# A change to a kernel

A Trainium2 kernel in Tile. Each change is traced through the code before it is run; then its result is given, and at the end why.

## The inputs

From the reference program:

~~~python
D_MODEL = 1024
BATCH = 1
SEQ = 256
DEPTH = 2
GRID_W = 64
CTX_LEN = 256
N_MIXERS = 3
N_LAYERS_A = (DEPTH + 2) // N_MIXERS
N_LAYERS_B = (DEPTH + 1) // N_MIXERS
N_LAYERS_C = DEPTH // N_MIXERS
N_MOD = 6
HEAD_DIM = 64
N_HEADS = D_MODEL // (2 * HEAD_DIM)
V_HEAD_DIM = 2 * HEAD_DIM
Q_BLOCK = 128
ROPE_THETA = 10000.0
D_FF = 4 * D_MODEL
HYENA_EMB_DIM = 33
HYENA_FILTER_ORDER = 64
HYENA_SHORT_WIDTH = 3
HYENA_DECAY_TARGET = 1e-2
HYENA_FAST_DECAY_PCT = 0.3
HYENA_SLOW_DECAY_PCT = 1.5
CONV_WIDTH = 31
NORM_EPS = 1e-6
LN_EPS = 1e-5
DEPTH_2 = 1
MIX = D_MODEL // 2
GM_CHUNK = 128
GM_GROUPS = 4
GM_GW = MIX // GM_GROUPS
CONV_WIDTH_2 = 4
LRU_BLOCKS = 8
LRU_BW = MIX // LRU_BLOCKS
LRU_C = 8.0
N_HEADS_2 = 8
HEAD_DIM_2 = MIX // N_HEADS_2
N_KV = 2
HPG = N_HEADS_2 // N_KV
CMP_LEN = 32
CMP_STRIDE = 16
SLC_LEN = 64
SLC_TOPN = 8
WIN = 512
NSA_Q = N_HEADS_2 * HEAD_DIM_2
NSA_KV = N_KV * HEAD_DIM_2
POOL_WINDOWS = (2, 4, 8, 16)
POOL_GROUPS = len(POOL_WINDOWS)
EPS = 1e-6
def setup_inputs(seed=0):
    out = dict(first_inputs(seed))
    for name, value in second_inputs(seed + 1).items():
        if name != "x":
            out[name + "_2"] = value
    return out
def setup_inputs(seed=0):
    import zlib
    import numpy as np
    out = dict(_drawn_inputs(seed))
    spreads = {}
    factors = {'hy_b_short': 2.827,
     'hy_b_out': 29.431,
     'gm_norm_g_2': 32.541,
     'gm_b_2': 27.744,
     'lru_ba_2': 64.0,
     'lru_bx_2': 51.35,
     'cmp_pe_2': 59.614,
     'pool_scale_2': 22.033,
     'router_b_group_2': 56.104,
     'router_b_expert_2': 42.949,
     'final_norm_g_2': 8.366,
     'attn_subln': 3.244,
     'hy_b_in': 4.776,
     'conv_b_2': 6.045,
     'lru_wa_2': 3.603,
     'norm2_g_2': 8.0}
    for name, (base, spread) in spreads.items():
        noise = np.random.default_rng([zlib.crc32(name.encode()), seed]).standard_normal(out[name].shape)
        drawn = base * np.exp(spread * noise) if base else spread * noise
        out[name] = jnp.asarray(drawn.astype(out[name].dtype))
    for name, factor in factors.items():
        out[name] = (out[name] * factor).astype(out[name].dtype)
    return out
~~~

## The kernel

This version passes the check below. Parts that the changes do not touch are left out, as marked.

~~~python
import math
from contextlib import ExitStack, nullcontext
from functools import partial
from itertools import chain, cycle
import numpy as np
import concourse.bass as bass
import concourse.tile as tile
from concourse import mybir
from concourse._compat import with_exitstack
F32 = mybir.dt.float32
F32R = mybir.dt.float32r
BF16 = mybir.dt.bfloat16
# ... lines 13 to 15 left out
AX = mybir.AxisListType
PSUM = bass.MemoryType.PSUM
D = 1024
S = 256
# ... lines 20 to 26 stand in the diff
    f64 = np.float64
    p = np.arange(128)
    t = np.arange(256)
    out = {}
# ... lines 31 to 38 left out
    th = 2 * np.pi / 512 * (k + 0.5)
    fwd = np.outer(t, th)
# ... lines 41 to 56 left out
    out["iota"] = np.broadcast_to(np.arange(1, 65)[None, :], (128, 64))
# ... lines 58 to 72 left out
    ww = (np.float32(2.0 * math.pi) * t.astype(np.float32) / np.float32(256)).astype(np.float32)
# ... lines 74 to 83 left out
    cols, at = [], {}
# ... lines 85 to 87 left out
        at[name] = (o, v.shape[1])
# ... lines 89 to 92 left out
class Scratch:
    def __init__(self, t, names):
        self.t, self.at = t, {n: [2 * i, 2 * i + 1] for i, n in enumerate(names)}
    def tile(self, shape, dtype, name):
        i = self.at[name].pop(0)
        self.at[name].append(i)
        return self.t[:, i * 512:i * 512 + 512]
class Kernel:
    def __init__(self, ctx, tc, a, cst, out, dbg=None):
        self.tc, self.nc, self.a, self.cst, self.out = tc, tc.nc, a, cst, out
        self.dbg = dbg or {}
        P = lambda name, bufs, **kw: ctx.enter_context(tc.tile_pool(name=name, bufs=bufs, **kw))
        self.cp = P("cp", 1)
        self.sp = P("sp", 4)
        self.raw_st = ExitStack()
        self.rawp = self.raw_st.enter_context(self.pool("rawp", 3, side="right"))
        self.half_st = ExitStack()
        self.hip = self.half_st.enter_context(self.pool("hip", 5))
        self.lop = self.half_st.enter_context(self.pool("lop", 5))
        self.acc = P("acc", 4, space=PSUM)
        self.psp = P("psp", 4, space=PSUM)
# ... lines 114 to 118 left out
    def pool(self, name, bufs=1, side=None):
        return self.tc.tile_pool(name=name, bufs=bufs, reuse_waits="tile", side=side)
    def ps(self):
        return self.psp.tile([128, 512], F32, name="ps")
    def ps2(self):
        return self.acc.tile([128, 512], F32, name="acc")
# ... lines 125 to 129 left out
        t = (pool or self.cp).tile([128, n], F32, name="c_" + name)
        (eng or self.nc.scalar).dma_start(t[0:p, :], self.cst[0:p, o:o + n])
        return t
    def bcast(self, ap1d_off, tensor, n):
# ... lines 134 to 141 stand in the diff
            v = v.rearrange("p (a b) -> p a b", a=src.shape[1])
        self.nc.sync.dma_start(v, src)
        return t
    def split(self, hi, lo, src, scale=None, pin=lambda ins: ins):
        nc = self.nc
        if scale is None:
            pin(nc.scalar.activation(hi, src, AF.Copy))
            pin(nc.vector.tensor_sub(lo, src, hi.bitcast(F32)))
        else:
            nc.scalar.activation(hi, src, AF.Copy, scale=scale)
            nc.vector.scalar_tensor_tensor(lo, src, scale, hi.bitcast(F32), op0=ALU.mult, op1=ALU.subtract)
    def weight_parts(self, src, by, raw=None):
        raw = self.raw(src) if raw is None else raw
        a, b = src.shape[1], src.shape[2]
        rv = raw.rearrange("p (a b) -> p a b", a=a)
        def half(h, pin=lambda ins: ins):
            hi = self.hip.tile([128, 1024], F32R, name="whi")
            lo = self.lop.tile([128, 1024], F32R, name="wlo")
# ... lines 160 to 166 left out
            self.split(hv, lv, v, pin=pin)
            return hv, lv
        return [partial(half, h) for h in range(2)]
    def weight(self, src, by, raw=None):
        return [f() for f in self.weight_parts(src, by, raw)]
    def mm3(self, out, lh, ll, rh, rl, start, stop, **kw):
        m = self.nc.tensor.matmul
        m(out, lh, rh, start=start, stop=False, **kw)
        m(out, lh, rl, start=False, stop=False, **kw)
        m(out, ll, rh, start=False, stop=stop, **kw)
    def small(self, n, name, p=128):
        return self.sp.tile([128, n], F32, name=name)
    def rstd(self, ss, n, name, scale=1.0 / D, eps=1e-6):
        r = self.small(n, name + "_r")
        self.nc.gpsimd.tensor_scalar(r, ss, scale, eps, op0=ALU.mult, op1=ALU.add)
        q = self.small(n, name + "_q")
        self.nc.gpsimd.tensor_tensor(q, r, self.mhalf[:, 0:n], op=ALU.pow)
        return q
    def evac(self, out, src):
        self.nc.scalar.activation(out, src, AF.Copy)
# ... lines 187 to 191 left out
    def setup(self):
# ... lines 193 to 197 left out
        ident = cp.tile([128, 128], F32, name="ident")
        nc.gpsimd.memset(ident, 1.0)
        nc.gpsimd.affine_select(ident, ident, pattern=[[1, 128]], base=0, channel_multiplier=-1,
                                compare_op=ALU.is_equal, fill=0.0)
# ... lines 202 to 214 left out
        self.ident = ident
        self.ones = cp.tile([128, 128], F32, name="ones")
# ... lines 217 to 220 left out
        th = cp.tile([16, 128], F32, name="cth")
        nc.scalar.activation(th, rc, AF.Tanh, scale=0.5)
        nc.vector.scalar_tensor_tensor(th, th, 1.0, rc, op0=ALU.add, op1=ALU.mult)
        nc.vector.tensor_scalar(th, th, 0.5, None, op0=ALU.mult)
        self.k0 = cp.tile([128, 128], F32, name="k0")
        self.k1 = cp.tile([128, 128], F32, name="k1")
        self.k2 = cp.tile([128, 128], F32, name="k2")
        pt = self.ps()
# ... lines 229 to 253 left out
    def mod_first(self, pool):
        nc, a = self.nc, self.a
        w = a["w_mod"][0].rearrange("(k p) n -> p k n", p=128)
        ps = [self.ps() for _ in range(3)]
        am = [pool.tile([128, 512], F32, name=f"am{i}") for i in range(2)]
        for kc in range(8):
            raw = self.raw(w[:, kc, 0:2048])
# ... lines 261 to 271 left out
        pt = self.ps()
# ... lines 273 to 280 left out
        pt = self.ps()
# ... lines 282 to 297 left out
    def mod_gen(self, l, j, gain=None, gate=None):
        nc, a = self.nc, self.a
        acc = self.gp.tile([128, D], F32, name="macc")
# ... lines 301 to 304 left out
            g = self.gp.tile([128, D], F32, name="gate")
            nc.sync.dma_start(g, self.bcast(l * D, gate, D))
        for k2 in range(4):
            raw = self.raw(w[:, 2 * k2:2 * k2 + 2, j * D:j * D + D])
# ... lines 309 to 352 left out
        for _ in range(n):
# ... lines 354 to 357 left out
        for _ in gen:
# ... lines 359 to 369 left out
    def norm_u(self, src, t, G, sh, hi, lo, col=0):
# ... lines 371 to 373 left out
    def norm_steps(self, src, t, G, sh, hi, lo, bank, pin, col=0):
# ... lines 375 to 377 left out
        def sq():
            junk = tr.tile([128, D], BF16, name="junku", bufs=2)
            ss = self.small(2, "ss")
# ... lines 381 to 387 left out
        def turn():
# ... lines 389 to 418 left out
    def passage(self, carry, G, sh, hi, lo, srcs, early):
        nc, tr, h = self.nc, self.tr, self.h
        acc, gate = carry
        halves = [x for s in srcs for x in self.weight_parts(s, "k")]
        ww = [x() for x in halves[:early]]
        pin = self.tc.keep_in_program_order
        ps, yg, r = {}, {}, {}
# ... lines 426 to 429 left out
        def post(t):
            junk = tr.tile([128, D], BF16, name="junk", bufs=2)
            yg[t] = tr.tile([128, D], F32, name="yg", bufs=2)
            ss = self.small(2, "ssp")
            for b in range(2):
                c = 1 - b
                pin(nc.scalar.activation(junk[:, b * 512:b * 512 + 512], acc[t][b], AF.Square, scale=1.0 / 32,
                                         accum_out=ss[:, b:b + 1]))
# ... lines 438 to 441 left out
        def cols(t, i):
            ts = slice(t * 128, t * 128 + 128)
            if i == 0:
                ps[t] = self.ps2()
            for kc in range(8):
                wh, wl = ww[2 * i + kc // 4]
                self.mm3(ps[t][:, i * 256:i * 256 + 256], hi[:, kc, ts], lo[:, kc, ts], wh[:, kc % 4, :], wl[:, kc % 4, :],
                         start=(i == 0 and kc == 0), stop=(kc == 7), skip_group_check=True)
# ... lines 450 to 458 left out
    def units(self, acc, us, first=False, last=False, tmajor=False, ts=(0, 1), hs=(0, 1)):
        order = [(i, t) for t in ts for i in range(len(us))] if tmajor else [(i, t) for i in range(len(us)) for t in ts]
        for i, t in order:
            hi, lo, wh, wl = us[i]
            cs = slice(t * 128, t * 128 + 128)
            for h in hs:
                ds = slice(h * 512, h * 512 + 512)
                self.mm3(acc[t][h], hi[:, cs], lo[:, cs], wh[:, ds], wl[:, ds],
                         start=(first and i == 0), stop=(last and i == len(us) - 1))
# ... lines 468 to 470 left out
    def proj_t(self, ps, w, hi, lo, cols=slice(0, 256)):
# ... lines 472 to 656 left out
        acc = self.new_acc()
# ... lines 658 to 665 left out
        gate = self.bg_until(0, 2)
        self.units(acc, self.unit2(oT[3], wo[:, 6:8, :]), last=True, tmajor=True)
        return acc, gate
    def mlp(self, l, carry, kfp=None):
# ... lines 670 to 672 left out
        with self.pool(f"mlp{l}", 2) as pool:
# ... lines 674 to 701 left out
            def stage_first():
                pair = [[pool.tile([128, 2, 256], F32R, name=n, bufs=3) for n in ("hhi", "hlo")] for _ in range(2)]
                turns = []
                for t, ps in enumerate(cols):
# ... lines 706 to 709 left out
                    def turn(t=t, s=s):
# ... lines 711 to 734 left out
            us = stage_out(14) + stage_out(15)
            gate = self.bg_until(l, 5)
# ... lines 737 to 744 left out
    def filters(self, pool, kf):
        nc, a, tc = self.nc, self.a, self.tc
        k2 = self.k2
# ... lines 748 to 752 left out
        wo = self.rawp.tile([128, 2048], F32, name="raw")
# ... lines 754 to 757 left out
        for i in range(3):
# ... lines 759 to 767 left out
            mid = float(np.float32(np.floor((2 * math.pi - hi_) * 2 ** 21) / 2 ** 21))
# ... lines 769 to 780 left out
        draw = self.rawp.tile([128, 2048], F32, name="raw")
# ... lines 782 to 784 left out
        for half in range(2):
            hf = pool.tile([128, 2, 512], F32, name="hf")
# ... lines 787 to 818 left out
    def hyena(self, carry, kf):
        nc, a = self.nc, self.a
        k1 = self.k1
        w = a["hy_w_in"][0].rearrange("(k p) n -> p k n", p=128)
        wo = a["hy_w_out"][0].rearrange("(k p) n -> p k n", p=128)
        with ExitStack() as st:
# ... lines 825 to 831 left out
            cols = self.passage(carry, self.bg_until(1, 1), self.mod[1, 0], uhi, ulo,
                                [w[:, :, part * D:part * D + 256] for part in (1, 2)], 1)
            self.dump("h1", self.h)
            dp = st.enter_context(self.pool("hyd"))
            tabs = {}
            def table(name):
                thi = dp.tile([128, 2, 2, 256], F32R, name=name + "hi")
                tlo = dp.tile([128, 2, 2, 256], F32R, name=name + "lo")
# ... lines 840 to 861 left out
            def vx(half):
                for c2 in range(2):
# ... lines 864 to 871 left out
                    def turn(zs=zs, cs=slice(c2 * 256, c2 * 256 + 256)):
# ... lines 873 to 879 left out
                    if cc == 0:
# ... lines 881 to 885 left out
                        def first(sb=sb, conv=conv, turn=turn):
# ... lines 887 to 897 left out
                    for part in (1, 2):
                        ww = self.weight(srcs[part - 1], "c")
# ... lines 900 to 906 left out
            def x0s(c2):
                ww = self.weight(w[:, :, c2 * 256:c2 * 256 + 256], "c")
# ... lines 909 to 914 left out
            def dft(half, m, y=None):
                thi, tlo = tabs["dft"]
# ... lines 917 to 935 left out
            def idft(half, y):
                thi, tlo = tabs["idft"]
                yh, yl = y
                res = []
                for c2 in range(2):
# ... lines 941 to 955 left out
                    res.append((cc, (hi, lo)))
# ... lines 957 to 971 left out
            acc = self.new_acc()
            for t in range(2):
                for h in range(2):
                    nc.tensor.matmul(acc[t][h], self.ones[32 * h:32 * h + 1, :], brow[32 * h:32 * h + 1, :],
                                     start=True, stop=False)
            for cc, pair in r0:
                self.units(acc, self.unit2(pair, wo[:, cc:cc + 2, :]))
            us = []
            for cc, pair in idft(1, y1):
                us += self.unit2(pair, wo[:, cc:cc + 2, :])
            self.units(acc, us, last=True, tmajor=True)
            gate = self.bg_until(1, 2)
        self.open_tr()
        return acc, gate
    def hybrid(self, carry):
        nc, a = self.nc, self.a
        k2 = self.k2
# ... lines 989 to 991 left out
        with ExitStack() as st:
            pool = st.enter_context(self.pool("hb"))
            uhi, ulo = [self.up.tile([128, 8, 256], F32R, name="raw", bufs=2) for _ in range(2)]
            vps = self.passage(carry, k2[:, 0:8], None, uhi, ulo, [w[:, :, c:c + 256] for c in (512, 768)], 1)
            self.dump("h3", self.h)
# ... lines 997 to 1003 stand in the diff
            s_gm = ExitStack()
            gmp = s_gm.enter_context(self.pool("gm"))
            gm = self.gmlp(gmp, wp, ys[0], vps)
            next(gm)
            s_pl = ExitStack()
            plp = s_pl.enter_context(self.pool("pl"))
            plw = s_pl.enter_context(self.pool("plw", 2))
            pl = self.pool_mixer(plp, plw, ys[3])
            s_nsa = ExitStack()
            np_ = s_nsa.enter_context(self.pool("nsa", side="right"))
            nw = s_nsa.enter_context(self.pool("nsaw", 2, side="right"))
            qT, kv = self.nsa_in(np_)
            nsa = self.side(self.nsa(np_, nw, ys[2], qT, kv))
# ... lines 1017 to 1022 left out
            mp = s_mg.enter_context(self.pool("mg"))
            mg = mp.tile([128, 4, 512], F32, name="merged")
            s_lru = ExitStack()
            lp = s_lru.enter_context(self.pool("lru"))
            lw = s_lru.enter_context(self.pool("lruw", 2))
            lru = self.lru(lp, lw, ys[1])
            for n, b in enumerate((3, 0, 1, 2)):
                if b == 1:
# ... lines 1031 to 1034 left out
                    self.pre = self.raw_st.enter_context(self.pool("pre", NPRE, side="right"))
                for dp in range(4):
                    ps = self.hproj(3864 + b * D + dp * 256)
                    th = mp.tile([128, 512], F32, name="mgth", bufs=2)
                    nc.scalar.activation(th, ps, AF.Tanh, scale=0.5)
                    if dp % 2 == 0:
                        wbr = self.weight(wb[b][:, :, dp * 256:dp * 256 + 512], "c")
                    if n >= 2:
                        self.moe_prefetch(PRE[n - 2][dp])
                    pb = self.ps()
                    yh, yl = ys[b]
                    wh, wl = wbr[dp % 2]
                    for i in range(2):
                        for k in range(4):
                            cs = slice(i * 128, i * 128 + 128)
                            self.mm3(pb[:, i * 256:i * 256 + 256], wh[:, k, cs], wl[:, k, cs],
                                     yh[:, k, :], yl[:, k, :], start=(k == 0), stop=(k == 3))
                    self.tick()
                    if n == 0:
                        nc.vector.scalar_tensor_tensor(mg[:, dp], th, 1.0, pb, op0=ALU.add, op1=ALU.mult)
                    else:
                        nc.vector.scalar_tensor_tensor(th, th, 1.0, pb, op0=ALU.add, op1=ALU.mult)
                        nc.vector.tensor_add(mg[:, dp], mg[:, dp], th)
                    if n == 3:
                        mh, ml = (y[:, 2 * (dp % 2):2 * (dp % 2) + 2, :] for y in ys[3])
# ... lines 1060 to 1074 stand in the diff
                junk = mp.tile([128, 512], F32, name="mgth", bufs=2)
                self.units(acc, us, last=True, ts=(t,), hs=(h,))
                for f in todo:
                    f()
                todo = self.router_in(acc[t][h], t, h, hT, junk)
# ... lines 1080 to 1082 left out
        return acc
    def hproj(self, col):
        w, uhi, ulo = self.hb
        ww = self.weight(w[:, :, col:col + 256], "c")
        ps = self.ps()
        for i in range(2):
            self.proj_t(ps[:, i * 256:i * 256 + 256], ww[i], uhi, ulo)
            self.tick()
        return ps
    def gelu2(self, out, ps, wp):
# ... lines 1093 to 1097 left out
        nc.scalar.activation(s, s, AF.Tanh, scale=GELU_C)
        nc.vector.scalar_tensor_tensor(out, s, 1.0, ps, op0=ALU.add, op1=ALU.mult)
    def flat_split(self, y, sl, src, scale=None):
        hi, lo = (t[:, sl, :].rearrange("p a b -> p (a b)") for t in y)
        self.split(hi, lo, src, scale)
    def nsa_in(self, pool):
# ... lines 1104 to 1106 left out
        ps = [self.ps() for _ in range(2)]
        for k4 in range(2):
            raw = self.raw(w[:, 4 * k4:4 * k4 + 4, 2048:2560])
            for h in range(2):
                whi = self.hip.tile([128, 1024], F32R, name="whi")
                wlo = self.lop.tile([128, 1024], F32R, name="wlo")
                for k in range(2):
                    ks = slice(k * 512, k * 512 + 512)
# ... lines 1115 to 1134 left out
    def nsa(self, pool, wp, y, qT, kv):
        nc, a = self.nc, self.a
        w, uhi, ulo = self.hb
        ident = self.ident
# ... lines 1139 to 1141 left out
        src = a["cmp_pe_2"][0].rearrange("c l d -> (c l) d")
# ... lines 1143 to 1153 left out
        pt = self.ps()
# ... lines 1155 to 1159 left out
        for c in range(2):
            w1 = self.rawp.tile([128, 2048], F32, name="raw")
# ... lines 1162 to 1165 left out
            kk = []
# ... lines 1167 to 1181 left out
        hid = pool.tile([32, 128], F32, name="hid")
        hv = hps[0:32, 0:128]
        nc.scalar.activation(hid, hv, AF.Square)
        nc.vector.tensor_scalar(hid, hid, 0.044715, 1.0, op0=ALU.mult, op1=ALU.add)
        nc.vector.tensor_mul(hid, hid, hv)
        nc.scalar.activation(hid, hid, AF.Tanh, scale=GELU_C)
        nc.vector.scalar_tensor_tensor(hid, hid, 1.0, hv, op0=ALU.add, op1=ALU.mult)
# ... lines 1189 to 1197 left out
        pt = self.ps()
# ... lines 1199 to 1215 left out
        pt = self.ps()
# ... lines 1217 to 1292 left out
        def turn(es):
# ... lines 1294 to 1303 left out
        def values(c, g, eT):
# ... lines 1305 to 1311 left out
            hs = slice((j % 2) * 64, (j % 2) * 64 + 64)
# ... lines 1313 to 1321 left out
        us = [(c, g) for c in range(4) for g in range(2)]
# ... lines 1323 to 1338 left out
    def lru(self, pool, wp, y):
        nc, a = self.nc, self.a
        k2 = self.k2
# ... lines 1342 to 1427 left out
    def gmlp(self, pool, wp, y, vps):
# ... lines 1429 to 1432 left out
        gb = pool.tile([128, 4, 128], F32, name="gb")
# ... lines 1434 to 1440 left out
        def rest():
            ss = self.small(2, "vss")
# ... lines 1443 to 1446 left out
            pt = self.psp.tile([128, 4, 128], F32, name="ps")
# ... lines 1448 to 1479 left out
    def pool_mixer(self, pool, wp, y):
        nc, a = self.nc, self.a
        k2 = self.k2
# ... lines 1483 to 1485 left out
        Z = 16
        xs = []
        def rest():
            for g in range(4):
                x = xs[g]
                cur = x
                for k in range(g + 1):
                    d = 1 << k
                    nxt = wp.tile([128, Z + 256], F32, name="pls", bufs=3)
                    nc.vector.tensor_add(nxt[:, d:], cur[:, d:], cur[:, 0:Z + 256 - d])
                    if k < g:
                        nc.vector.memset(nxt[:, 0:d], 0.0)
                    cur = nxt
# ... lines 1499 to 1504 left out
                self.split(y[0][:, g, :], y[1][:, g, :], pt[:, 0:256], scale=k2[:, 40 + g:41 + g])
                yield
        for c2 in range(2):
            ps = self.hproj(3352 + c2 * 256)
            for i in range(2):
                x = pool.tile([128, Z + 256], F32, name=f"plx{2 * c2 + i}")
                nc.gpsimd.memset(x[:, 0:Z], 0.0)
                nc.scalar.activation(x[:, Z:], ps[:, i * 256:i * 256 + 256], AF.Copy)
                xs.append(x)
        return self.side(rest())
    def moe_prefetch(self, n):
        w = self.moe_weights(0)
        srcs = [w[i][:, :, 1024 * j:1024 * j + 1024] for i in range(2) for j in range(4)]
        w = self.moe_weights(2)
        srcs += [w[i][:, :, 1024 * j:1024 * j + 1024] for i in range(2) for j in range(4)]
        for _ in range(n):
            if len(self.fetched) < NPRE + 3:
                t = (self.pre if len(self.fetched) < NPRE else self.hby).tile([128, 2048], F32, name="raw")
                self.fetched.append(self.raw2(srcs[len(self.fetched)], t))
# ... lines 1524 to 1534 stand in the diff
        nc, a = self.nc, self.a
        self.wr = wr = self.up.tile([128, 8, 20], F32, name="wr")
        nc.scalar.dma_start(wr[:, :, 0:4], a["router_w_group_2"][0].rearrange("(k p) n -> p k n", p=128))
        nc.scalar.dma_start(wr[:, :, 4:20], a["router_w_expert_2"][0].rearrange("(k p) n -> p k n", p=128))
        self.br = br = self.up.tile([128, 20], F32, name="br")
        nc.scalar.dma_start(br[:, 0:4], self.bcast(0, a["router_b_group_2"], 4))
        nc.scalar.dma_start(br[:, 4:20], self.bcast(0, a["router_b_expert_2"], 16))
        nc.vector.tensor_mul(wr, wr, self.k2[:, 48:56, None].to_broadcast([128, 8, 20]))
        self.g2 = self.cp.tile([128, 8], F32, name="g2")
        nc.scalar.dma_start(self.g2, a["norm2_g_2"][0].rearrange("(p k) -> p k", k=8))
        self.lg = self.cp.tile([128, 2, 20], F32, name="r_lg")
        at = {"tri_lt": self.r1, "iota": self.r2[:, 0:64], "rank": self.r0[:, 0:36]}
        for n, dst in at.items():
            nc.scalar.dma_start(dst, self.c_dram(n))
        self.tri, self.iota, self.rank = at.values()
        self.rms = []
    def router_in(self, y, t, half, hT, junk):
        nc = self.nc
        h = self.h[:, t, half * 512:half * 512 + 512]
        if half == 0:
            self.ss = self.small(2, "ss")
# ... lines 1556 to 1563 stand in the diff
        hv = hT[:, 4 * half:4 * half + 4, t * 128:t * 128 + 128]
        if t and half:
            self.turned = nc.vector.tensor_copy(hv, pt.rearrange("p (a b) -> p a b", a=4))
        else:
            self.evac(hv, pt.rearrange("p (a b) -> p a b", a=4))
        if half:
# ... lines 1570 to 1575 stand in the diff
                nc.tensor.matmul(pr, hv[:, i, :], self.wr[:, 4 * half + i, :], start=(half == 0 and i == 0),
                                 stop=(half == 1 and i == 3))
        def norm():
            nc.vector.scalar_tensor_tensor(self.lg[:, t], pr, self.rms[t], self.br, op0=ALU.mult, op1=ALU.add)
        return [logits, norm] if half else [logits]
    def moe_weights(self, e):
        a = self.a
        return [a["moe_w_gate_2"][0, e:e + 2].rearrange("e (p k) n -> p e (k n)", p=128),
                a["moe_w_up_2"][0, e:e + 2].rearrange("e (p k) n -> p e (k n)", p=128),
                a["moe_w_down_2"][0, e:e + 2].rearrange("e (k p) n -> p e k n", p=128)]
# ... lines 1586 to 1613 stand in the diff
        buf = wp.tile([128, 512], F32, name="th", bufs=1)
        d = buf[:, 0:160].rearrange("p (s i j) -> p s i j", s=10, i=4)
        rk, ex, top = (buf[:, o:o + 40].rearrange("p (s e) -> p s e", s=10) for o in (160, 200, 240))
        V.tensor_tensor(d, X[:, :, None, :].to_broadcast([128, 10, 4, 4]), X[:, :, :, None].to_broadcast([128, 10, 4, 4]),
                        op=ALU.subtract)
        d16 = d.rearrange("p s i j -> p s (i j)")
        V.tensor_tensor(d16, d16, rank[:, None, 0:16].to_broadcast([128, 10, 16]), op=ALU.is_gt)
        V.tensor_reduce(rk, d, axis=AX.X, op=ALU.add)
        r4 = rk.rearrange("p (t s) e -> p t s e", t=2)
        go = px.tile([128, 2, 4], F32, name="r_go")
# ... lines 1624 to 1641 stand in the diff
        V.tensor_reduce(m, X, axis=AX.X, op=ALU.max)
        V.tensor_sub(ex, X, m[:, :, None].to_broadcast([128, 10, 4]))
        nc.scalar.activation(ex, ex, AF.Exp)
        V.tensor_mul(ex, ex, top)
        V.tensor_reduce(sm, ex, axis=AX.X, op=ALU.add)
        V.reciprocal(sm, sm)
        s5 = sm.rearrange("p (t s) -> p t s", t=2)
        V.tensor_mul(go, go, s5[:, :, 1:5])
        V.tensor_mul(go, go, s5[:, :, 0:1].to_broadcast([128, 2, 4]))
        V.tensor_mul(comb.rearrange("p t (g e) -> p t g e", g=4),
                     ex.rearrange("p (t s) e -> p t s e", t=2)[:, :, 1:5, :], gb)
        pn = self.ps()
        nc.tensor.matmul(pn[:, 0:16], self.ones, sel[:, 0], start=True, stop=False)
        nc.tensor.matmul(pn[:, 0:16], self.ones, sel[:, 1], start=False, stop=True)
        mxc = T("mxc")[:, 0:1]
        V.tensor_reduce(mxc, pn[:, 0:16], axis=AX.X, op=ALU.max)
        over = pool.tile([128, 1], I32, name="over")
# ... lines 1659 to 1702 stand in the diff
        with tc.If(rv > 0):
            with tc.For_i(0, 16, 1) as e:
                wg, wu = [a[n][0, bass.ds(e, 1)].rearrange("o (p k) n -> p (o k) n", p=128)
                          for n in ("moe_w_gate_2", "moe_w_up_2")]
                wd = a["moe_w_down_2"][0, bass.ds(e, 1)].rearrange("o (k p) n -> p (o k) n", p=128)
# ... lines 1708 to 1756 stand in the diff
                if j:
# ... lines 1758 to 1797 stand in the diff
                nc.scalar.activation(th, ps, AF.Tanh, scale=0.5)
                nc.vector.scalar_tensor_tensor(th, th, 1.0, ps, op0=ALU.add, op1=ALU.mult)
        nc.vector.tensor_mul(th, th, gu[1])
        return th
    def moe_turn(self, th, hT):
        nc = self.nc
        pt = self.ps()
        for f in range(4):
            fs = slice(f * 128, f * 128 + 128)
            nc.tensor.transpose(pt[:, fs], th[:, fs], self.ident)
        self.evac(hT, pt)
        return hT.rearrange("p (a b) -> p a b", a=4)
    def moe_down(self, wp, hT, PT, cw, w, yacc):
        nc = self.nc
        ps = [self.ps() for _ in range(2)]
        for k in range(4):
            ww = w(k)
            for h in range(2):
                for e in range(2):
                    nc.tensor.matmul(ps[h][64 * e:64 * e + 64, :], hT[:, k, 64 * e:64 * e + 64],
                                     ww[e][:, h * 512:h * 512 + 512], start=(k == 0), stop=(k == 3), skip_group_check=True)
        for h in range(2):
            self.moe_add(wp, ps[h], h, PT, cw, yacc)
    def moe_add(self, wp, ps, h, PT, cw, yacc):
        nc = self.nc
        yh = wp.tile([128, 512], F32R, name="yeh")
        yl = wp.tile([128, 512], F32R, name="yel")
        self.split(yh, yl, ps, scale=cw)
        for t in range(2):
            lt = PT[:, t * 128:t * 128 + 128]
            nc.tensor.matmul(yacc[t][h], lt, yh, start=False, stop=True, skip_group_check=True)
            nc.tensor.matmul(yacc[t][h], lt, yl, start=False, stop=True, skip_group_check=True)
    def final(self, yacc, h, x, ss, g, wp):
        nc = self.nc
        for t in range(2):
# ... lines 1833 to 1839 stand in the diff
            o = self.out[0].rearrange("(t p) d -> p t d", p=128)
            for t in range(2):
                r = ss[:, 2 + t:3 + t]
# ... lines 1843 to 1853 stand in the diff
            self.gp = gp
            carry = self.layer0()
            self.setup_late()
            with self.pool("kfp") as kfp:
                self.open_tr()
                carry, kf = self.mlp(0, carry, kfp)
# ... lines 1860 to 1867 stand in the diff
    Kernel(ctx, tc, a, cst, out, dbg).build()
_INS = ['x', 'c', 'ctx', 'c_ctx', 'w_mod', 'b_mod', 'norm_mix_pre', 'norm_mix_post', 'norm_mlp_pre', 'norm_mlp_post',
        'w_mlp_in', 'w_mlp_out', 'attn_w_qkv', 'attn_w_out', 'attn_lambda', 'attn_subln', 'hy_w_in', 'hy_b_in',
        'hy_w_short', 'hy_b_short', 'hy_filt_w1', 'hy_filt_b1', 'hy_filt_w2', 'hy_filt_b2', 'hy_filt_freq',
# ... lines 1872 to 1875 left out
        'final_norm_g_2']
def kernel(**inputs):
# ... lines 1878 to 1887 left out
    out = nc.dram_tensor("out", (1, S, D), F32, kind="ExternalOutput").ap()
# ... lines 1889 to 1892 left out
~~~

## The check

Each version is built for the chip and then run in the instruction-level simulator with its race detector on. The run must end, and the outputs must be finite and agree with the reference within bounds. A version can fail by a data race, a semaphore race, a deadlock, NaN or inf, wrong values, a read of memory that it has not written, or a refusal by the build. The simulator fills memory that was never written with NaN and refuses most reads of bytes that still belong to an earlier tile. Tile gives a tile its slot at its first write; tiles of one tag take their slots in the order in which the code first writes them, while other ready work may be reordered; a deadlock over slots is found when the kernel is built. The race detector takes semaphore waits and drains, with what follows from them, as order. Queue order serves between TensorE's matmuls and transposes, except in the row-tile case below; on another engine it does not order a compute instruction's write after an earlier compute instruction's read, whatever the distance. It also counts as data races, when nothing orders them, two engines on one PSUM bank and 32-partition quadrant, reads included; two matmuls from different row tiles of one tiling mode into one bank and quadrant; and two Pool instructions in which different Q7 cores both read or both write the same 16 partitions, the cores being counted from each operand's start partition. A wait on an engine's compute instruction covers its earlier compute instructions. Most reads of SBUF or PSUM bytes last written under another tensor's name are refused, padding included.

## Change 1, to the kernel above

~~~diff
--- before.py
+++ after.py
@@ -20,7 +20,6 @@
 NEG = -1e30
 BG = (1, 1)
 NPRE = 7
-PAD = 72
 PRE = (2, 2, 2, 1), (1, 0, 1, 1)
 GELU_C = math.sqrt(2.0 / math.pi)
 def _host_consts():
@@ -134,8 +133,8 @@
         return bass.AP(tensor=tensor.tensor, offset=tensor.offset + ap1d_off, ap=[[0, 128], [1, n]])
     def raw_tile(self):
         return self.rawp.tile([128, 2048], F32, name="raw")
-    def raw(self, src, b=None):
-        t = self.raw_tile()
+    def raw(self, src, pool=None):
+        t = (pool or self.rawp).tile([128, 2048], F32, name="raw")
         n = src.shape[1] * (src.shape[2] if len(src.shape) == 3 else 1)
         v = t[:, 0:n]
         if len(src.shape) == 3:
@@ -997,7 +996,7 @@
             self.hby = self.raw_st.enter_context(self.pool("hby", 3, side="right"))
             self.gw = wp = Scratch(self.hby.tile([128, 2048], F32, name="raw"), ("g0", "g1"))
             ys = {b: self.hby.tile([128, 2, 4, 256], F32R, name="raw") for b in (0, 1)}
-            ys.update({b: pool.tile([128, 2, 4, 256], F32R, name=f"yb{b}") for b in (3, 2)})
+            ys.update({b: pool.tile([128, 2, 4, 256], F32R, name=f"yb{b}") for b in (2, 3)})
             ys = {b: (y[:, 0], y[:, 1]) for b, y in ys.items()}
             self.hb = (w, uhi, ulo)
             self.router_load()
@@ -1060,15 +1059,14 @@
                         self.split(mh.rearrange("p a b -> p (a b)"), ml.rearrange("p a b -> p (a b)"), mg[:, dp], scale=0.5)
                         if dp == 0:
                             acc = self.new_acc()
-                            for t in range(2):
-                                for h in range(2):
-                                    nc.tensor.matmul(acc[t][h], self.ident, self.h[:, t, h * 512:h * 512 + 512],
-                                                     start=True, stop=False)
                             us = []
                         us = us + self.unit2((mh, ml), wo[:, 2 * dp:2 * dp + 2, :])
                         if dp < 2:
-                            self.units(acc, us)
+                            self.units(acc, us, first=(dp == 0))
                             us = []
+                        elif dp == 2:
+                            self.units(acc, us[:1])
+                            us = us[1:]
             hT = mg.rearrange("p a (b c) -> p (a b) c", b=2)
             todo = []
             for t, h in ((0, 0), (0, 1), (1, 0), (1, 1)):
@@ -1524,11 +1522,18 @@
     def raw2(self, src, t=None):
         if t is None:
             p = next(self.ring)
-            t = p.tile([128, 2048], F32, name="raw", **({"bufs": 2} if p is self.up else {})) if p is not None else self.h.rearrange("p t d -> p (t d)")
-        if src is None:
+            if p is self.hip:
+                t = [q.tile([128, 1024], F32, name=n) for q, n in ((self.hip, "whi"), (self.lop, "wlo"))]
+            else:
+                t = p.tile([128, 2048], F32, name="raw", **({"bufs": 2} if p is self.up else {}))
+        if isinstance(t, list):
+            if src is not None:
+                for i in range(2):
+                    self.nc.sync.dma_start(t[i], src[:, i])
             return t
-        self.nc.sync.dma_start(t.rearrange("p (e n) -> p e n", e=2), src)
-        return t
+        if src is not None:
+            self.nc.sync.dma_start(t.rearrange("p (e n) -> p e n", e=2), src)
+        return [t[:, 0:1024], t[:, 1024:2048]]
     def fetch(self, src):
         return self.fetched.pop(0) if self.fetched else self.raw2(src)
     def router_load(self):
@@ -1556,8 +1561,8 @@
             if t == 0:
                 self.pr = self.ps()
         ss = self.ss
-        self.evac(h, y)
-        nc.vector.tensor_tensor_reduce(junk, y, h, 1.0, 0.0, ALU.mult, ALU.add, accum_out=ss[:, half:half + 1])
+        nc.vector.tensor_add(h, y, h)
+        nc.vector.tensor_tensor_reduce(junk, h, h, 1.0, 0.0, ALU.mult, ALU.add, accum_out=ss[:, half:half + 1])
         pt = self.ps()
         for i in range(4):
             nc.tensor.transpose(pt[:, i * 128:i * 128 + 128], h[:, i * 128:i * 128 + 128], self.ident)
@@ -1570,6 +1575,7 @@
             m = self.small(1, "sm")
             nc.gpsimd.tensor_tensor(m, ss[:, 0:1], ss[:, 1:2], op=ALU.add)
             self.rms.append(self.rstd(m, 1, "rs"))
+        self.evac(y, h)
         pr = self.pr[:, t * 20:t * 20 + 20]
         def logits():
             for i in range(4):
@@ -1586,28 +1592,21 @@
     def moe(self, yacc):
         nc, a, tc = self.nc, self.a, self.tc
         st = ExitStack()
+        post = st.enter_context(self.pool("post"))
         px = pool = st.enter_context(self.pool("moe"))
         wp = st.enter_context(self.pool("moew", 2))
-        thi = pool.tile([128, 2, D], F32R, name="thi")
-        tlo = pool.tile([128, 2, D], F32R, name="tlo")
-        xt = [pool.tile([128, 2048], F32, name="xe")]
-        pool.tile([128, PAD], F32, name="pad")
-        post = [st.enter_context(self.pool(f"post{i}")) for i in range(4)]
-        first = [post[1]] + [self.rawp] * 3 + [self.up] * 2 + [post[0], post[2], None, post[3]]
-        loop = [self.pre] * NPRE + [self.hby] * 3 + [post[1]] + [self.rawp] * 3 + [post[0], post[2], None, post[3]]
-        self.ring = chain(first, cycle(loop))
+        first = [self.hip] * 2 + [self.rawp] * 2 + [self.up] * 2
+        last = [self.rawp, post] + [self.hip] * 3
+        loop = [self.pre] * NPRE + [self.hby] * 3 + first[:-1] + last
+        self.ring = chain(first + last, cycle(loop))
+        xt = [pool.tile([128, 1024], F32, name=f"xe{i}") for i in range(2)]
         tri, iota, rank, lg = self.tri, self.iota, self.rank, self.lg
         sel = pool.tile([128, 2, 16], F32, name="sel")
         comb = pool.tile([128, 2, 16], F32, name="comb")
         slot = pool.tile([128, 2, 16], F32, name="slot")
         V = nc.vector
-        self.moe_t = (thi, tlo, iota)
-        def unit(t):
-            for h in range(2):
-                hs = slice(h * 512, h * 512 + 512)
-                self.split(thi[:, t, hs], tlo[:, t, hs], yacc[t][h], scale=self.rms[t])
-        with tc.issue_after(self.turned.ins):
-            unit(0)
+        for t in range(2):
+            nc.scalar.activation(self.h[:, t], self.h[:, t], AF.Copy, scale=self.rms[t])
         T = lambda n, *s: px.tile([128, 10] + list(s), F32, name="r_" + n)
         X = lg.rearrange("p t (s e) -> p (t s) e", e=4)
         m, sm = T("m"), T("sm")
@@ -1624,18 +1623,19 @@
         t4 = top.rearrange("p (t s) e -> p t s e", t=2)
         V.tensor_scalar(go, r4[:, :, 0, :], 0.5, None, op0=ALU.is_lt)
         gb = go[:, :, :, None].to_broadcast([128, 2, 4, 4])
-        last = V.scalar_tensor_tensor(sel.rearrange("p t (g e) -> p t g e", g=4), r4[:, :, 1:5, :], 1.5, gb,
-                                      op0=ALU.is_lt, op1=ALU.mult)
-        with tc.issue_after(last.ins):
-            unit(1)
+        V.scalar_tensor_tensor(sel.rearrange("p t (g e) -> p t g e", g=4), r4[:, :, 1:5, :], 1.5, gb,
+                               op0=ALU.is_lt, op1=ALU.mult)
         pn = self.ps()
         nc.tensor.matmul(pn[:, 0:32], tri, sel.rearrange("p t n -> p (t n)"), start=True, stop=False, skip_group_check=True)
         nc.tensor.matmul(pn[:, 16:32], self.ones, sel[:, 0], start=False, stop=True, skip_group_check=True)
         sf = slot.rearrange("p t n -> p (t n)")
         V.scalar_tensor_tensor(sf, pn[:, 0:32], 1.0, sel.rearrange("p t n -> p (t n)"), op0=ALU.add, op1=ALU.mult)
         cols = lambda x, e, n: [x[:, :, i:i + 1] for i in range(e, e + n)]
-        gather = lambda e, p: self.moe_gather(wp, p, slot[:, :, e:e + 4], cols(comb, e, 4))
-        nxt = gather(0, xt[0])
+        gather = lambda e, p, **kw: self.moe_gather(wp, p, slot[:, :, e:e + 2], cols(comb, e, 2), **kw)
+        pair = self.fetch
+        gate = self.ps()
+        w = self.moe_weights(0)[0]
+        nxt = gather(0, xt[0], mid=lambda x, j: self.moe_part(gate, x, j, pair(w[:, :, 1024 * j:1024 * j + 1024])))
         turn = nxt.pop()
         V.tensor_tensor(t4, r4, rank[:, 16:36].rearrange("p (s e) -> p s e", s=5)[:, None].to_broadcast([128, 2, 5, 4]),
                         op=ALU.is_lt)
@@ -1659,44 +1659,41 @@
         V.tensor_scalar(over, mxc, 64.5, None, op0=ALU.is_gt)
         self.dump("comb", comb)
         self.dump("slot", slot)
-        halves = lambda t: [t[:, 0:1024], t[:, 1024:2048]]
-        pair = lambda src: halves(self.fetch(src))
         for e in range(0, 16, 2):
             w = self.moe_weights(e)
-            if e % 4 == 0:
-                xs = nxt
-            i = e % 4 // 2
+            xs = nxt
             if e == 14:
-                spare = xt[0]
-                nc.scalar.dma_start(spare[0:1, 1536:2048], a["final_norm_g_2"][None, 0:512])
-                nc.scalar.dma_start(spare[32:33, 1536:2048], a["final_norm_g_2"][None, 512:1024])
+                fg = xt[0]
                 for h in range(2):
-                    ps = self.ps()
-                    nc.tensor.matmul(ps, self.ones[32 * h:32 * h + 1, :], spare[32 * h:32 * h + 1, 1536:2048], start=True, stop=True)
-                    self.evac(spare[:, 512 + h * 512:1024 + h * 512], ps)
+                    nc.scalar.dma_start(fg[32 * h:32 * h + 1, 0:512], a["final_norm_g_2"][None, h * 512:h * 512 + 512])
+                ps = [self.ps() for _ in range(2)]
+                for h in range(2):
+                    nc.tensor.matmul(ps[h], self.ones[32 * h:32 * h + 1, :], fg[32 * h:32 * h + 1, 0:512], start=True, stop=True)
+                for h in range(2):
+                    self.evac(fg[:, h * 512:h * 512 + 512], ps[h])
             down = lambda: self.moe_down(wl, hid, *way, lambda k: pair(v[2][:, :, k, :]), yacc)
             if e == 14:
                 down()
-            th = self.moe_up(wp, xs[0], i, lambda n, j: pair(w[n][:, :, 1024 * j:1024 * j + 1024]))
+            th = self.moe_up(wp, xs[0], lambda n, j: pair(w[n][:, :, 1024 * j:1024 * j + 1024]), gate)
+            gate = None
             if turn:
                 turn()
                 turn = None
             if e == 2:
-                xt.append(self.up.tile([128, 2048], F32, name="raw", bufs=2))
                 wl = Scratch(self.up.tile([128, 2048], F32R, name="raw", bufs=2), ("yeh", "yel"))
-            if e % 4 == 2 and e < 14:
-                nxt = gather(e + 2, xt[e % 8 < 4])
+            if e < 14:
+                nxt = gather(e + 2, xt[e % 4 == 0])
                 nxt.pop()()
             if 0 < e < 14:
                 down()
-            hid = self.moe_turn(th, wp.tile([128, 512], F32, name="hT") if e < 14 else spare[:, 0:512])
-            way, v = (xs[1][i], xs[2][i]), w
+            hid = self.moe_turn(th, wp.tile([128, 512], F32, name="hT"))
+            way, v = xs[1:3], w
         out = []
         for h in range(2):
             for j in range(2):
                 t = self.raw2(None)
                 for k in range(2):
-                    nc.sync.dma_start(t[:, k * 1024:k * 1024 + 1024].rearrange("p (e n) -> p e n", e=2),
+                    nc.sync.dma_start(t[k].rearrange("p (e n) -> p e n", e=2),
                                       w[2][:, :, 2 * j + k, h * 512:h * 512 + 512])
                 out.append(t)
         rv = nc.values_load(over[0:1, 0:1], min_val=0, max_val=1)
@@ -1708,49 +1705,50 @@
                 for off in (64, 192):
                     x, PT, CW, turn = self.moe_gather(wp, xt[1], slot[:, :, 0:1], cols(comb, 0, 1) * 2, (off, off + 64))
                     turn()
-                    two = lambda src: [self.raw(src)[:, 0:1024]] * 2
-                    th = self.moe_up(wp, x, 0, lambda n, j: two((wg, wu)[n][:, 2 * j:2 * j + 2, :]))
+                    two = lambda src: [self.raw(src, self.pre)[:, 0:1024]] * 2
+                    th = self.moe_up(wp, x, lambda n, j: two((wg, wu)[n][:, 2 * j:2 * j + 2, :]))
                     hf = self.moe_turn(th, wp.tile([128, 512], F32, name="hT"))
-                    self.moe_down(wl, hf, PT[0], CW[0], lambda k: two(wd[:, k:k + 1, :]), yacc)
+                    self.moe_down(wl, hf, PT, CW, lambda k: two(wd[:, k:k + 1, :]), yacc)
                 for x in (slot, comb):
                     nxt = wp.tile([128, 512], F32, name="th", bufs=1)[:, 0:32].rearrange("p (t n) -> p t n", t=2)
                     nc.vector.tensor_copy(nxt, x)
                     nc.vector.tensor_copy(x[:, :, 0:15], nxt[:, :, 1:16])
         ss = self.small(4, "sso")
-        y = self.raw2(None).rearrange("p (t d) -> p t d", t=2)
+        y = self.raw2(None)
         for h in range(2):
             ps = self.ps()
             for k in range(4):
                 for e in range(2):
-                    o = (k % 2) * 1024 + e * 512
-                    nc.tensor.matmul(ps[64 * e:64 * e + 64, :], hid[:, k, 64 * e:64 * e + 64], out[2 * h + k // 2][:, o:o + 512],
+                    nc.tensor.matmul(ps[64 * e:64 * e + 64, :], hid[:, k, 64 * e:64 * e + 64],
+                                     out[2 * h + k // 2][k % 2][:, e * 512:e * 512 + 512],
                                      start=(k == 0), stop=(k == 3), skip_group_check=True)
-            self.moe_add(wl, ps, h, xs[1][1], xs[2][1], yacc)
-            self.final(yacc, h, y, ss, spare[:, 512 + h * 512:1024 + h * 512], wp)
+            self.moe_add(wl, ps, h, *way, yacc)
+            self.final(yacc, h, y, ss, fg[:, h * 512:h * 512 + 512], wp)
         st.close()
-    def moe_gather(self, wp, x, slots, combs, offs=None):
+    def moe_gather(self, wp, x, slots, combs, offs=None, mid=None):
         nc = self.nc
-        thi, tlo, iota = self.moe_t[0:3]
-        n = len(combs)
-        P = wp.tile([128, 2, n, 64], F32R, name="P")
+        iota = self.iota
+        P = wp.tile([128, 2, 2, 64], F32, name="P")
         if offs:
             for t in range(2):
-                for i in range(n):
+                for i in range(2):
                     nc.vector.tensor_scalar(P[:, t, i, :], iota, float(offs[i]), slots[:, t], op0=ALU.add, op1=ALU.is_equal)
         else:
             for t in range(2):
-                nc.vector.tensor_tensor(P[:, t], iota[:, None, :].to_broadcast([128, n, 64]),
-                                        slots[:, t, :, None].to_broadcast([128, n, 64]), op=ALU.is_equal)
-        x = x[:, 0:n * 512].rearrange("p (k n s) -> p k n s", k=8, n=n)
-        for k2 in range(4):
-            pt = self.psp.tile([128, 2, n, 64], F32, name="ps")
+                nc.vector.tensor_tensor(P[:, t], iota[:, None, :].to_broadcast([128, 2, 64]),
+                                        slots[:, t, :, None].to_broadcast([128, 2, 64]), op=ALU.is_equal)
+        x = x.rearrange("p (k n) -> p k n", k=8)
+        for k2 in range(5 if mid else 4):
+            if mid and k2 > 1:
+                mid(x, k2 - 2)
+            if k2 == 4:
+                mid(x, 3)
+                break
+            pt = self.psp.tile([128, 2, 128], F32, name="ps")
             for j in range(2):
                 k = 2 * k2 + j
-                m = 0
                 for t in range(2):
-                    for src in (thi, tlo):
-                        nc.tensor.matmul(pt[:, j], src[:, t, k:D:8], P[:, t], start=(m == 0), stop=(m == 3))
-                        m += 1
+                    nc.tensor.matmul(pt[:, j], self.h[:, t, k:D:8], P[:, t], start=(t == 0), stop=(t == 1))
             for j in range(2):
                 k = 2 * k2 + j
                 g = self.g2[:, k:k + 1]
@@ -1758,40 +1756,39 @@
                     nc.vector.tensor_scalar(x[:, k], pt[:, j], g, None, op0=ALU.mult)
                 else:
                     nc.scalar.activation(x[:, k], pt[:, j], AF.Copy, scale=g)
-        PT, CW = [], []
+        if offs:
+            pT = wp.tile([128, 2, 2, 64], F32R, name="P").rearrange("p a b c -> p (a b c)")
+            cw = self.small(1, "ssp")
+        else:
+            pT = wp.tile([128, 256], F32R, name="PT", bufs=3)
+            cw = self.sp.tile([128, 1], F32, name="cw", bufs=3)
         def turn():
-            for i in range(0, n, 2):
-                pt = self.ps()
-                Pf = P.bitcast(F32)
+            pt = self.ps()
+            for t in range(2):
+                nc.tensor.transpose(pt[:, t * 128:t * 128 + 128], P[:, t].rearrange("p a b -> p (a b)"), self.ident)
+            for j in range(2):
                 for t in range(2):
-                    nc.tensor.transpose(pt[:, t * 128:t * 128 + 128], Pf[:, t, i:i + 2].rearrange("p a b -> p (a b)"),
-                                        self.ident)
-                for j in range(2):
-                    for t in range(2):
-                        nc.tensor.matmul(pt[64 * j:64 * j + 64, 256:257], Pf[:, t, i + j], combs[i + j][:, t],
-                                         start=(t == 0), stop=(t == 1), skip_group_check=True)
-                if offs:
-                    pT = wp.tile([128, 2, 2, 64], F32R, name="P").rearrange("p a b c -> p (a b c)")
-                else:
-                    pT = wp.tile([128, 256], F32R, name="PT", bufs=4)
-                nc.scalar.activation(pT, pt[:, 0:256], AF.Copy)
-                cw = self.small(1, "ssp") if offs else self.sp.tile([128, 1], F32, name="cw", bufs=4)
-                nc.vector.tensor_scalar(cw, pt[:, 256:257], 0.5, None, op0=ALU.mult)
-                PT.append(pT)
-                CW.append(cw)
-        return [x, PT, CW, turn]
-    def moe_up(self, wp, x, i, w):
+                    nc.tensor.matmul(pt[64 * j:64 * j + 64, 256:257], P[:, t, j], combs[j][:, t],
+                                     start=(t == 0), stop=(t == 1), skip_group_check=True)
+            nc.scalar.activation(pT, pt[:, 0:256], AF.Copy)
+            nc.vector.tensor_scalar(cw, pt[:, 256:257], 0.5, None, op0=ALU.mult)
+        return [x, pT, cw, turn]
+    def moe_part(self, ps, x, j, ww):
+        for kk in range(2):
+            k = 2 * j + kk
+            for e in range(2):
+                self.nc.tensor.matmul(ps[64 * e:64 * e + 64, :], x[:, k, 64 * e:64 * e + 64], ww[e][:, kk * 512:kk * 512 + 512],
+                                      start=(k == 0), stop=(k == 7), skip_group_check=True)
+    def moe_up(self, wp, x, w, gate=None):
         nc = self.nc
         gu = []
         for n in range(2):
-            ps = self.ps()
-            for j in range(4):
-                ww = w(n, j)
-                for kk in range(2):
-                    k = 2 * j + kk
-                    for e in range(2):
-                        nc.tensor.matmul(ps[64 * e:64 * e + 64, :], x[:, k, 2 * i + e, :], ww[e][:, kk * 512:kk * 512 + 512],
-                                         start=(k == 0), stop=(k == 7), skip_group_check=True)
+            if n or gate is None:
+                ps = self.ps()
+                for j in range(4):
+                    self.moe_part(ps, x, j, w(n, j))
+            else:
+                ps = gate
             gu.append(ps)
             if n == 0:
                 th = wp.tile([128, 512], F32, name="th", bufs=1)
@@ -1833,7 +1830,7 @@
             junk = wp.tile([128, 512], F32, name="hT")
             nc.scalar.activation(junk, yacc[t][h], AF.Square, scale=1.0 / 32, accum_out=ss[:, 2 * h + t:2 * h + t + 1])
         for t in range(2):
-            nc.vector.tensor_mul(x[:, t, h * 512:h * 512 + 512], yacc[t][h], g)
+            nc.vector.tensor_mul(x[t][:, h * 512:h * 512 + 512], yacc[t][h], g)
         if h == 0:
             nc.gpsimd.tensor_scalar(ss[:, 0:2], ss[:, 0:2], 1e-6, None, op0=ALU.add)
         if h:
@@ -1843,11 +1840,11 @@
                 nc.gpsimd.tensor_tensor(r, r, ss[:, t:t + 1], op=ALU.add)
                 nc.gpsimd.tensor_tensor(r, r, self.mhalf[:, 0:1], op=ALU.pow)
                 if t:
-                    nc.scalar.activation(x[:, t], x[:, t], AF.Copy, scale=r)
-                    nc.scalar.dma_start(o[:, t], x[:, t])
+                    nc.scalar.activation(x[t], x[t], AF.Copy, scale=r)
+                    nc.scalar.dma_start(o[:, t], x[t])
                 else:
-                    nc.vector.tensor_scalar(x[:, t], x[:, t], r, None, op0=ALU.mult)
-                    nc.sync.dma_start(o[:, t], x[:, t])
+                    nc.vector.tensor_scalar(x[t], x[t], r, None, op0=ALU.mult)
+                    nc.sync.dma_start(o[:, t], x[t])
     def build(self):
         self.setup()
         with self.pool("gp", 2) as gp:
@@ -1860,8 +1857,8 @@
                 carry = self.hyena(carry, kf)
             carry, _ = self.mlp(1, carry)
         yacc = self.hybrid(carry)
+        self.moe(yacc)
         self.half_st.close()
-        self.moe(yacc)
         self.raw_st.close()
 @with_exitstack
 def tile_kernel(ctx, tc, a, cst, out, dbg=None):
~~~

### Trace

1. The hunks, in order.
- `PAD` and the `pad` tile go; `raw` takes a pool argument.
- `yb2`/`yb3` creation order swaps.
- `hybrid`: the identity seed of `acc` goes, `first=(dp == 0)`; one unit issues at dp 2.
- `raw2` returns two [128,1024] halves, either of one tile or a `whi`/`wlo` pair.
- `router_in`: `h = y + h` on VectorE, then `self.evac(y, h)` into PSUM.
- `moe`: `thi`/`tlo` go, `self.h` is scaled in place; new ring; `xe0`, `xe1`; gather per pair; early `gate` bank; `fg = xt[0]`; last `hid` takes tag `hT`; the `If` body loads from `self.pre`.
- `moe_gather`: fp32 `P`, `mid` hook, `PT`/`cw` with 3 slots; `moe_part` is split out.
- `final` indexes `x[t]`; `half_st` closes after `moe`.

2. Start of `acc`. At dp 0, `start=(first and i == 0)` fires on the first matmul into each `acc[t][h]`, which covers 128 partitions by 512 columns. `unit2` is left out; `wo[:, 2*dp:2*dp+2, :]` gives it two k-chunks. dp 0 and 1 issue two units each, dp 2 issues one and keeps one, dp 3 adds two, and `last=True` issues those three. The total is 8. The kept unit reads the 0:2 slice of `ys[3]`, while dp 3 writes 2:4.

3. The seed written by ScalarE. Does `moe_add` with `start=False` add to the value from `self.evac(y, h)` or overwrite it? The Trainium skill, PSUM — Partial Sum Buffer, states that ScalarE writes neither set nor clear the written-bits, and that a later matmul without `first_mm` adds where the bit is set. It warns that such a seed is lost where an earlier `first_mm` left the bit clear. The only `start=True` on these banks is the one in step 2, and it writes the whole bank and so sets every bit. All later starts go to `psp` banks, so the seed is added to. The write is fp32, a 4-byte dtype. `tensor_add(h, y, h)` takes one PSUM input, which is the limit on that page.

4. Order around `h`. `evac(y, h)` reads the `h` that `tensor_add` wrote, so it follows that instruction's read of `y`. `activation(self.h[:, t], self.h[:, t], ..., scale=self.rms[t])` overwrites bytes that the transposes and `evac(y, h)` read. All are accesses to one tracked tile outside any critical section, so Tile emits the write-after-read waits, the ScalarE-to-ScalarE one included. `yacc` keeps the unscaled residual, and the gather sees `h·rms`, the value `thi + tlo` held. The removed `issue_after` blocks carried only NoSync edges. The ring entry `None`, which overwrote `self.h`, is gone from both lists.

5. Gather with `mid`. k2=0 writes `x` for k 0,1, and k2=1 for k 2,3. k2=2 calls `mid(x, 0)`, reading k 0,1, then writes k 4,5. k2=3 calls `mid(x, 1)`, reading k 2,3, then writes k 6,7. k2=4 calls `mid(x, 2)` and `mid(x, 3)`. Every read follows its write. In `gate`, e=0 starts on partitions 0–63 and e=1 on 64–127, which are different quadrants. In `pt`, group j=0 ends at t=1 before j=1 starts. `P[:, t]` is [2,64], so column n = 64·expert + slot, matching `x[:, k, 64 * e:64 * e + 64]`. Both operands are fp32 in SBUF. The output is [128,128] against a [128,2,64] moving operand: 128 elements each; the builder's shape test is not printed.

6. Tag `ps`, 4 slots. First writes run `pn`, pt0, pt1, `gate`, pt2, pt3, second `pn`, up, turn. Only `gate` is long-lived. Its reader writes `th` (1 slot), which waits for `buf`. The last reader of `buf` is the `comb` product, which needs nothing from `gate`. Three slots stay free to rotate, so no cycle forms.

7. Ring count. `PRE` sums to 7+3 = 10 prefetches: gate 0 ×4, up 0 ×4, gate 2 ×2. The fetch order is `mid` ×4, up ×4, then gate of e=2, which agrees. Weight tiles number 8·12 = 96, so the ring gives 86 plus `y`, 87 in all. `first + last` has 11 entries and `loop` has 7+3+5+5 = 20. The `out` tiles are draws 83–86, loop positions 12–15: hip, rawp, rawp, up. `y` is position 16, rawp. `rawp` has 3 slots, two for `out` and one for `y`, and the `If` body uses `self.raw(src, self.pre)`, whose 7 slots are free by then. `up` has 2 slots: `first` uses both during the up pass of e=2, `wl` then keeps one, and `loop` holds `up` once through `first[:-1]`. `hip`/`lop` are still open and each draw is consumed in order.

8. Halves. `src[:, i]` is expert i's [128,1024] block into `t[i]`, read as `ww[e]`. For `out`, `t[k]` holds chunk 2j+k as (e, 512); the read `out[2 * h + k // 2][k % 2][:, e * 512:...]` at h=1, k=3 takes tile 3 (j=1), half 1, chunk 3. The `whi` pair is written under its own tile before each read.

9. `xt`, `PT`, `cw`. e=0 gathers pair 2 into `xt[1]`, e=2 pair 4 into `xt[0]`, e=12 pair 14 into `xt[1]`. At e=14, `fg = xt[0]` held pair 12, last read in the up pass of e=12. At e=6 the turn writes `PT` of pair 8 while pair 4 awaits `down()` and pair 6 is live: three tiles, `bufs=3`. `P(0)` is released by `turn()` before `P(2)` is needed, and it has a second slot besides.

10. `fg`. DMAs fill partitions 0 and 32, columns 0:512. The two matmuls come from different row tiles, but `ps = [self.ps() for _ in range(2)]` gives each its own bank. Both are written before the evacuation that overwrites `fg[:, 0:512]`, so the second row is read intact. The `If` body gathers into `xt[1]`, leaving `fg` alone.

11. Tag `hT`, 2 slots. At e=14 `down()` consumes the previous `hid` first. The last `hid` then keeps one slot until the h=1 matmuls. `hf` in the `If` body and `junk` in `final` use the other in turn; each is released by its own readers without needing `hid` freed. `way` at the end is pair 14's `PT` and `cw`, as `xs[1][1]`, `xs[2][1]` were.

12. Space per partition during `moe`. Before: `thi`, `tlo`, `xe` 24 KiB, four `post` 32, `P` 4, `PT` 4, so 64 KiB. After: `hip`+`lop` 40, `post` 8, `xe0/1` 8, `P` 2, `PT` 3, so 61 KiB. Demand falls by 3 KiB; the absolute total cannot be formed from the printed lines. Other callers of `raw` are left out; the printed ones pass one argument.

13. Weighing. No step reached a fault. The riskiest new access is `moe_add` accumulating onto the ScalarE-written `yacc`; it is closed by `self.units(acc, us, first=(dp == 0))`, whose full-bank write leaves all bits set. The remaining risk lies in placement of the pools and the operand shapes of step 5, both build matters. The forecast is a pass.

Verdict before the run: it passes the check (chance of passing: 80 in 100).

### Result

The version deadlocked.

~~~text
DeadlockException: Deadlock detected!
Tile hT_12591 (needed by I-12480, BassTileConditionalBlock from kernel.py::1700) is waiting for a slot of tag 'hT' (without tag= or offset=, a tile's tag is its name) of pool 'moew' (bufs=2); only 1 of that tag's slots is held (by hT_12446), but this control-flow block can't start until as many are free as its body uses.
If the tiles on a line above must be live at the same time, raise bufs= for their tag or give some of them another tag.
  line 1886, in kernel: with tile.TileContext(nc) as tc:
~~~

## Trying a fix

The message says that hT_12591, a tile the `If` body needs, waits for tag `hT` of pool `moew` (bufs=2) while hT_12446 holds one slot, and a control-flow block starts only when as many slots are free as its body uses. The body's `for off in (64, 192):` unrolls to two `wp.tile([128, 512], F32, name="hT")`, so it needs both. The held tile is the last `hid`, which change 1 moved from `spare[:, 0:512]` into this tag; its readers come after the block, so it cannot be released. Step 11 counted rotation inside the body, not admission to it. A repair must let the body manage with one slot, or keep `hid` elsewhere. One `hT` tile written by both turns needs no space, whose absolute total is unknown.

~~~diff
--- before.py
+++ after.py
@@ -1703,4 +1703,5 @@
                           for n in ("moe_w_gate_2", "moe_w_up_2")]
                 wd = a["moe_w_down_2"][0, bass.ds(e, 1)].rearrange("o (k p) n -> p (o k) n", p=128)
+                ht = wp.tile([128, 512], F32, name="hT")
                 for off in (64, 192):
                     x, PT, CW, turn = self.moe_gather(wp, xt[1], slot[:, :, 0:1], cols(comb, 0, 1) * 2, (off, off + 64))
@@ -1708,5 +1709,5 @@
                     two = lambda src: [self.raw(src, self.pre)[:, 0:1024]] * 2
                     th = self.moe_up(wp, x, lambda n, j: two((wg, wu)[n][:, 2 * j:2 * j + 2, :]))
-                    hf = self.moe_turn(th, wp.tile([128, 512], F32, name="hT"))
+                    hf = self.moe_turn(th, ht)
                     self.moe_down(wl, hf, PT, CW, lambda k: two(wd[:, k:k + 1, :]), yacc)
                 for x in (slot, comb):
~~~

The body now names one `hT` tile and the slot not held by `hid` is free after the e=14 `down()`. The second turn's write waits for the first pass's matmuls, which Tile orders. No bytes are added. The other tags of the tiles that the body allocates, `P`, `th`, `ps`, `ssp` and the `raw` slots of `self.pre`, have no tile live across the block by the printed lines. The risk is a second fault that the deadlock hid, in pool space, operand shapes or the simulator run. Chance of passing: 80 in 100.

The patched version passed the check.

The run confirms that one body tile of tag `hT` fits the free slot. The patch cures the fault for the check; the patched version was not run on a chip. It gives up the second `hT` slot, so the second turn's write waits for the first pass's matmuls. "A repair must let the body manage with one slot, or keep `hid` elsewhere" is false: `bufs=3` at all `hT` allocations also leaves two free. Its further 2 KiB per partition are less than the 3 KiB by which demand fell in step 12.

## Why change 1 failed

The deciding rule comes from the message: a control-flow block is admitted whole, against the slots free at its entry, and not tile by tile as its body runs. Before the change the last trip wrote `hid` into `spare[:, 0:512]`, so no `hT` slot was held at `tc.If(rv > 0)` and the two `hf` tiles had both slots. The builder refuses the schedule.

On a chip. The build stops while the instructions are being ordered, so no program exists and nothing reaches a chip.

The trace in hindsight. Step 11 went wrong: "`hf` in the `If` body and `junk` in `final` use the other in turn; each is released by its own readers without needing `hid` freed." It assumed that a tile inside `tc.If` gets and returns its slot one at a time, as in straight-line code. That holds for `junk`, which is outside the block. The block's demand per tag had to be counted at entry.

The printed code gave the numbers: `for off in (64, 192)`, `self.pool("moew", 2)`, and a `hid` that is read after the block. The removed `if e < 14 else spare[:, 0:512]` marked the last trip as a special case, and the trace did not ask why. Step 13 then ranked no slot risk at the block. The ring counts of step 7 (96, 86, 87, 11, 20) recount correctly. The trace named no second fault, and the patched version showed none in the check.

To carry over. When a change leaves a tile that a `tc.If` block's body does not use live across the block, or adds to the body a tile of a tag that such a tile holds there, count for that tag the tiles that the block's body allocates, static loops unrolled and the count capped at `bufs`, and compare that with `bufs` minus the slots held at entry. The cap is inferred from tag `th`: the body allocates four such tiles with `bufs=1`, and the patched version passes.
